# A change to a kernel

A Trainium2 kernel in Tile. Each change is traced through the code before it is run; then its result is given, and at the end why.

## The inputs

From the reference program:

~~~python
D_MODEL = 1024
BATCH = 1
SEQ = 512
DEPTH = 1
N_MEM = 256
EPS = 1e-6
ML_HEADS = 4
ML_QK_DIM = 128
ML_V_DIM = D_MODEL // ML_HEADS
ML_CHUNK = 64
ML_QK_W = ML_HEADS * ML_QK_DIM
ML_V_W = ML_HEADS * ML_V_DIM
FX_HEADS = 8
FX_HEAD_DIM = D_MODEL // FX_HEADS
FX_BLOCK = 128
FX_W = FX_HEADS * FX_HEAD_DIM
XA_HEADS = 4
XA_HEAD_DIM = D_MODEL // XA_HEADS
N_GROUPS = 4
EXPERTS_PER_GROUP = 8
N_EXPERTS = N_GROUPS * EXPERTS_PER_GROUP
TOP_K = 2
D_EXPERT = D_MODEL // 2
IN_SPLITS = (ML_QK_W, ML_QK_W, ML_V_W, ML_V_W, ML_HEADS, ML_HEADS,
             FX_W, FX_W, FX_W, FX_HEADS, D_MODEL, D_MODEL)
D_IN = 2 * ML_QK_W + 2 * ML_V_W + 2 * ML_HEADS + 3 * FX_W + FX_HEADS + 2 * D_MODEL
kernel_name = 'hybrid_mlstm_fox_hmoe_block'
_drawn_inputs = setup_inputs
def setup_inputs(seed: int = 0) -> dict:
    key = jax.random.key(seed)
    ks = jax.random.split(key, 32)
    f32 = jnp.float32
    L = DEPTH
    def nrm(k, shape, scale):
        return jax.random.normal(k, shape, f32) * scale
    def gain(k, shape):
        return 1.0 + 0.05 * jax.random.normal(k, shape, f32)
    return {
        'x': nrm(ks[0], (BATCH, SEQ, D_MODEL), 1.0),
        'mem': nrm(ks[1], (BATCH, N_MEM, D_MODEL), 1.0),
        'g_mix': gain(ks[2], (L, D_MODEL)),
        'w_in': nrm(ks[3], (L, D_MODEL, D_IN), D_MODEL ** -0.5),
        'b_ml_i': nrm(ks[4], (L, ML_HEADS), 0.1),
        'b_ml_f': jnp.linspace(3.0, 6.0, ML_HEADS, dtype=f32) + nrm(ks[5], (L, ML_HEADS), 0.1),
        'b_fx_f': jnp.linspace(1.0, 5.0, FX_HEADS, dtype=f32) + nrm(ks[6], (L, FX_HEADS), 0.1),
        'b_gate_ml': nrm(ks[7], (L, D_MODEL), 0.02),
        'b_gate_fx': nrm(ks[8], (L, D_MODEL), 0.02),
        'g_ml_head': gain(ks[9], (L, ML_V_W)),
        'w_proj_ml': nrm(ks[10], (L, ML_V_W, D_MODEL), ML_V_W ** -0.5),
        'w_proj_fx': nrm(ks[11], (L, FX_W, D_MODEL), FX_W ** -0.5),
        'w_out': nrm(ks[12], (L, D_MODEL, D_MODEL), D_MODEL ** -0.5),
        'g_xq': gain(ks[13], (L, D_MODEL)),
        'g_xmem': gain(ks[14], (L, D_MODEL)),
        'w_xq': nrm(ks[15], (L, D_MODEL, D_MODEL), D_MODEL ** -0.5),
        'w_xkv': nrm(ks[16], (L, D_MODEL, 2 * D_MODEL), D_MODEL ** -0.5),
        'w_xo': nrm(ks[17], (L, D_MODEL, D_MODEL), D_MODEL ** -0.5),
        'g_moe': gain(ks[18], (L, D_MODEL)),
        'w_rg': nrm(ks[19], (L, D_MODEL, N_GROUPS), D_MODEL ** -0.5),
        'b_rg': nrm(ks[20], (L, N_GROUPS), 0.01),
        'w_re': nrm(ks[21], (L, D_MODEL, N_EXPERTS), D_MODEL ** -0.5),
        'b_re': nrm(ks[22], (L, N_EXPERTS), 0.01),
        'w_gate': nrm(ks[23], (L, N_EXPERTS, D_MODEL, D_EXPERT), D_MODEL ** -0.5),
        'w_up': nrm(ks[24], (L, N_EXPERTS, D_MODEL, D_EXPERT), D_MODEL ** -0.5),
        'w_down': nrm(ks[25], (L, N_EXPERTS, D_EXPERT, D_MODEL), D_EXPERT ** -0.5),
        'g_final': gain(ks[26], (D_MODEL,)),
    }
def setup_inputs(seed=0):
    import zlib
    import numpy as np
    out = dict(_drawn_inputs(seed))
    spreads = {}
    factors = {'b_ml_i': 64.0,
     'b_gate_ml': 5.953,
     'b_gate_fx': 6.421,
     'g_xq': 3.392,
     'g_xmem': 4.158,
     'b_rg': 39.07,
     'b_re': 34.312,
     'g_moe': 3.833}
    for name, (base, spread) in spreads.items():
        noise = np.random.default_rng([zlib.crc32(name.encode()), seed]).standard_normal(out[name].shape)
        drawn = base * np.exp(spread * noise) if base else spread * noise
        out[name] = jnp.asarray(drawn.astype(out[name].dtype))
    for name, factor in factors.items():
        out[name] = (out[name] * factor).astype(out[name].dtype)
    return out
~~~

## The kernel

This version passes the check below. Parts that the changes do not touch are left out, as marked.

~~~python
from contextlib import ExitStack
import numpy as np
import concourse.bass as bass
import concourse.tile as tile
from concourse import bacc, bass_utils, mybir
from concourse.masks import make_identity
F32 = mybir.dt.float32
F32R = mybir.dt.float32r
BF = mybir.dt.bfloat16
F16 = mybir.dt.float16
I32 = mybir.dt.int32
U32 = mybir.dt.uint32
AF = mybir.ActivationFunctionType
OP = mybir.AluOpType
AX = mybir.AxisListType
PSUM = bass.MemoryType.PSUM
P = 128
T = 512
NB = T // P
D = 1024
KB = D // P
EPS = 1e-6
XS = 1024.0
FAR = 1.0e6
BIG = 1.0e30
ML_H, ML_DK, ML_DV = 4, 128, 256
FX_H, FX_D = 8, 128
XA_H, XA_D = 4, 256
N_MEM = 256
NG, EPG, NE = 4, 8, 32
DE = 512
CAP = 64
NPAIR = NE // 2
MAXOV = 16
# ... lines 35 to 41 stand in the diff
C_GML, C_GFX = 6160, 7184
class Ctx:
    pass
def emit(ctx, tc, a):
    nc = tc.nc
    V, S, G, TE, SP = nc.vector, nc.scalar, nc.gpsimd, nc.tensor, nc.sync
    consts = ctx.enter_context(tc.tile_pool(name="consts", bufs=1))
    dram = ctx.enter_context(tc.tile_pool(name="dram", bufs=1, space=bass.MemoryType.DRAM))
    accp = ctx.enter_context(tc.tile_pool(name="accp", bufs=4, space=PSUM))
    attp = ctx.enter_context(tc.tile_pool(name="attp", bufs=2, space=PSUM))
    small = ctx.enter_context(tc.tile_pool(name="small", bufs=8))
    def acc():
        return accp.tile([P, 512], F32, name="acc", tag="acc")
    def pss():
        return attp.tile([P, 512], F32, name="pss", tag="s")
    def pso():
        return attp.tile([P, 512], F32, name="pso", tag="o")
    def left(name, bufs=1):
        return tc.tile_pool(name=name, bufs=bufs, side="left", reuse_waits="tile")
    def right(name, bufs=1):
# ... lines 62 to 68 stand in the diff
    V.memset(mhalf, -0.5)
    zc = consts.tile([P, P], F32, name="zc")
    V.memset(zc, 0.0)
    onec = consts.tile([P, 8], F32, name="onec")
    V.memset(onec, 1.0)
    def rpow(v, n=1, p=P):
        r = small.tile([P, n], F32, name="rpow", tag="rpow")
        G.tensor_tensor(r[:p], v, mhalf[:p, 0:1].to_broadcast([p, n]), op=OP.pow)
        return r
    def mm3(out, ah, al, bh, bl, start, stop, **kw):
        TE.matmul(out, ah, bh, start=start, stop=False, **kw)
        TE.matmul(out, ah, bl, start=False, stop=False, **kw)
        TE.matmul(out, al, bh, start=False, stop=stop, **kw)
    wp = None
    wx = []
    def load_w(src, k0, nk, c0, n):
        i = wx[0] if wx else -1
        if wx:
            wx[0] += 1
        pool, nb = (wx[1], 3) if i == 0 else (wp, 3)
        raw = pool.tile([P, 1024], F32, name="wraw", tag="wraw", bufs=nb)
        SP.dma_start(raw.rearrange("p (j n) -> p j n", j=nk),
                     src[k0 * P:(k0 + nk) * P, c0:c0 + n].rearrange("(j p) n -> p j n", p=P))
        if i == 3:
            h = wx[1].tile([P, 1024], F32R, name="wh", tag="wraw", bufs=3)
            l = wx[1].tile([P, 1024], F32R, name="wl", tag="wraw", bufs=3)
        else:
            h = wp.tile([P, 1024], F32R, name="wh", tag="wh", bufs=2)
            l = wp.tile([P, 1024], F32R, name="wl", tag="wl", bufs=2)
        S.activation(h, raw, AF.Copy)
        V.tensor_sub(l, raw, h.bitcast(F32))
        return h.rearrange("p (j n) -> p j n", j=nk), l.rearrange("p (j n) -> p j n", j=nk)
    def drain(g):
        for _ in g:
            pass
    def proj_cols_g(src, c0, hh, hl, ntok, evac):
        ps = [acc(), acc()]
        for k0 in range(0, KB, 4):
            wh, wl = load_w(src, k0, 4, c0, 256)
            for c in range(2):
                for j in range(4):
                    kb = k0 + j
# ... lines 111 to 115 left out
    def proj_cols(*args):
        drain(proj_cols_g(*args))
    class Rows:
        def __init__(self, src, c0, hh, hl, nb, evac):
            self.a = src, c0, hh, hl, nb, evac
            self.ps = [acc() for _ in range(nb // 2)]
        def load(self, k0):
            return load_w(self.a[0], k0, 4, self.a[1], 256)
        def block(self, k0, w, tb):
            _, _, hh, hl, _, _ = self.a
            o = self.ps[tb // 2][:, (tb % 2) * 256:(tb % 2 + 1) * 256]
            ts = slice(tb * P, (tb + 1) * P)
            for j in range(4):
                kb = k0 + j
                mm3(o, hh[kb][:, ts], hl[kb][:, ts], w[0][:, j], w[1][:, j], kb == 0 and tb % 2 == 0,
                    kb == KB - 1 and tb % 2 == 1, skip_group_check=True)
                yield
        def half(self, k0):
            w = self.load(k0)
            for tb in range(self.a[4]):
                yield from self.block(k0, w, tb)
        def done(self):
            for b in range(self.a[4] // 2):
                self.a[5](2 * b, 2, self.ps[b].rearrange("p (b n) -> p b n", b=2))
        def loads(self):
            self.ws = [self.load(k0) for k0 in (0, 4)]
        def of_block(self, tb):
            for h in range(2):
                yield from self.block(4 * h, self.ws[h], tb)
            self.a[5](tb, 1, self.ps[tb // 2].rearrange("p (b n) -> p b n", b=2)[:, tb % 2:tb % 2 + 1])
    def proj_rows(*args):
        r = Rows(*args)
        drain(r.half(0))
        drain(r.half(4))
        r.done()
    def split(h, l, src, scale=None):
        if scale is None:
            S.activation(h, src, AF.Copy)
# ... lines 154 to 157 left out
    def rstd_of(src, pool, n=D):
        junk = pool.tile([P, n], F32, name="junk", tag="junk")
        ss = small.tile([P, 1], F32, name="ss", tag="ss")
        S.activation(junk, src, AF.Square, accum_out=ss)
# ... lines 162 to 168 left out
    def norm_t(src, gb, pool, hh, hl, tb):
# ... lines 170 to 172 left out
        for j0 in range(0, KB, 4):
            pt = pss()
            for j in range(4):
                TE.transpose(pt[:, j * P:(j + 1) * P], xn[:, (j0 + j) * P:(j0 + j + 1) * P], ident)
            ptv = pt.rearrange("p (j t) -> p j t", j=4)
# ... lines 178 to 180 left out
    wp = ctx.enter_context(left("wp"))
# ... lines 182 to 189 left out
    with left("px") as px:
        xts = []
        for tb in range(NB):
            xts.append(px.tile([P, D], F32, name="xt", tag="xt", bufs=4))
# ... lines 194 to 196 left out
        for tb in range(NB):
# ... lines 198 to 204 left out
    def transpose_rows(dst, rows, n):
        pt = pss()
# ... lines 207 to 212 left out
    def gates():
        with left("pg") as pg:
# ... lines 215 to 228 left out
            cs = pg.tile([12, T], F32, name="cs")
# ... lines 230 to 244 left out
    at = s_at.enter_context(left("at"))
# ... lines 246 to 254 left out
    def qk_evac(store, scale=None):
        def f(c, ps):
            h = at.tile([P, T], F32R, name="qkh", tag="qkh" + store[0], bufs=3)
            l = at.tile([P, T], F32R, name="qkl", tag="qkl" + store[0], bufs=3)
            split(h, l, ps, scale)
            store[1].append((h, l))
# ... lines 261 to 295 left out
    def ml_head(hd, q, k, v, th):
# ... lines 297 to 314 left out
        for tb in range(NB):
# ... lines 316 to 323 left out
            ss = small.tile([P, 1], F32, name="hss", tag="hss")
# ... lines 325 to 334 left out
        for c in range(2):
            pt = pso()
# ... lines 337 to 351 left out
    def fx_head(hd, q, k, v, v0):
        bc = bc_row(4 + hd)
        ph, pl = ptile()
        for tb in range(NB):
# ... lines 356 to 371 left out
            pt = pso()
# ... lines 373 to 377 left out
        for sb in range(NB):
            b0 = 4 * sb if sb < 3 else 11
            b1 = 3 * sb + 4
# ... lines 381 to 407 left out
    def done_ml(nb, th, ps):
        V.scalar_tensor_tensor(A[nb], th, 1.0, ps, op0=OP.add, op1=OP.mult)
# ... lines 410 to 418 left out
    x1p = ctx.enter_context(left("x1p"))
    X1a = x1p.tile([P, NB, D], F32, name="x1")
    X1 = [X1a[:, tb] for tb in range(NB)]
    for tb in range(NB):
        SP.dma_start(X1[tb], a["x"][tb * P:(tb + 1) * P, :])
    s_mg = ExitStack()
    mgp = s_mg.enter_context(left("mg"))
    MG = [(mgp.tile([P, T], F32R, name=f"mgh{i}"), mgp.tile([P, T], F32R, name=f"mgl{i}"))
          for i in range(KB)]
    def done_fx(nb, th, ps):
        V.scalar_tensor_tensor(th, th, 1.0, ps, op0=OP.add, op1=OP.mult)
# ... lines 430 to 434 left out
    r2 = ExitStack()
    kvp = r2.enter_context(right("kv"))
    KT = [(kvp.tile([P, N_MEM], F32R, name=f"kth{i}"), kvp.tile([P, N_MEM], F32R, name=f"ktl{i}"))
          for i in range(KB)]
    VM = (kvp.tile([P, 2, D], F32R, name="vmh"), kvp.tile([P, 2, D], F32R, name="vml"))
    def resid_rows(src, hs, hl_, c):
        def ev(tb, n, ps):
            x = X1a[:, tb:tb + n, c * 256:(c + 1) * 256]
            V.tensor_add(x, x, ps)
        return Rows(src, c * 256, hs, hl_, NB, ev)
    xnp = r2.enter_context(right("xn"))
    XH = xnp.tile([P, KB, T], F32R, name="XH")
    XL = xnp.tile([P, KB, T], F32R, name="XL")
# ... lines 448 to 452 left out
    for b in range(2):
        mt = mp.tile([P, D], F32, name="mt", tag="mt", bufs=1)
        SP.dma_start(mt, a["mem"][b * P:(b + 1) * P, :])
        norm_t(mt, gxm, mp, MH, ML, b)
    mh = [MH[:, k] for k in range(KB)]
    mlo = [ML[:, k] for k in range(KB)]
    for c in range(4):
        rw = resid_rows(a["w_out"], [m[0] for m in MG], [m[1] for m in MG], c)
        if c < 3:
            drain(rw.half(0))
            drain(rw.half(4))
            rw.done()
        else:
            rw.loads()
# ... lines 467 to 473 stand in the diff
          for i in range(KB)]
    with right("xq") as xq:
        gxq = bcast_vec(xq, a["g_xq"], "gxq")
        for tb in range(NB):
            norm_t(X1[tb], gxq, xq, XH, XL, tb)
    for c in range(4):
        def ek(i, ps, c=c):
            split(KT[2 * c + i][0], KT[2 * c + i][1], ps)
        proj_cols(a["w_xkv"], c * 256, mh, mlo, N_MEM, ek)
    for c in range(4):
        def ev(b, n, ps, c=c):
            split(VM[0][:, b:b + n, c * 256:(c + 1) * 256], VM[1][:, b:b + n, c * 256:(c + 1) * 256], ps)
        proj_rows(a["w_xkv"], D + c * 256, mh, mlo, 2, ev)
    sm_.close()
    xh = [XH[:, k] for k in range(KB)]
    xl = [XL[:, k] for k in range(KB)]
    oth, otl = [o[0] for o in OT], [o[1] for o in OT]
    sc = XA_D ** -0.5
    with right("xa") as xa, tc.manual_schedule(engines={mybir.EngineType.PE}):
        PTX = [(xa.tile([P, 2, T], F32R, name=f"pxh{i}"), xa.tile([P, 2, T], F32R, name=f"pxl{i}"))
               for i in range(2)]
        def q_proj(hd, qs):
            def eq(i, ps):
# ... lines 497 to 499 left out
                qs.append((h, l))
            return proj_cols_g(a["w_xq"], hd * 256, xh, xl, T, eq)
        def xa_head(hd, qs, fill):
            ph, pl = PTX[hd % 2]
            pts = [pso(), pso()]
            ws = {}
            def scores(tb):
                ts = slice(tb * P, (tb + 1) * P)
                s = pss()
# ... lines 509 to 511 left out
                mx = small.tile([P, 1], F32, name="mx", tag="mx")
                V.reduce_max(mx, s[:, :N_MEM], axis=AX.X)
                V.tensor_scalar(mx, mx, -sc, None, op0=OP.mult)
                sm = small.tile([P, 1], F32, name="sm", tag="sm")
                w = xa.tile([P, N_MEM], F32, name="xw", tag="xw", bufs=3)
                S.activation(w, s[:, :N_MEM], AF.Exp, bias=mx[:, 0:1], scale=sc, accum_out=sm)
                V.reciprocal(sm, sm)
                V.tensor_scalar(w, w, sm[:, 0:1], None, op0=OP.mult)
                ws[tb] = w
            def turn(tb):
                for m in range(2):
                    TE.transpose(pts[m][:, tb * P:(tb + 1) * P], ws[tb][:, m * P:(m + 1) * P], ident)
            scores(0)
            scores(1)
            fill(3)
            turn(0)
            scores(2)
            fill(3)
            turn(1)
            scores(3)
            fill(3)
            turn(2)
            fill(3)
            turn(3)
            for m in range(2):
                split(ph[:, m], pl[:, m], pts[m])
            fill(99)
            for c in range(2):
                o = pss()
                cs = slice(hd * 256 + c * P, hd * 256 + (c + 1) * P)
                for m in range(2):
                    mm3(o, VM[0][:, m, cs], VM[1][:, m, cs], ph[:, m], pl[:, m], m == 0, m == 1)
                split(OT[2 * hd + c][0], OT[2 * hd + c][1], o)
        qs = []
        drain(q_proj(0, qs))
        rows_o = []
        for hd in range(XA_H):
# ... lines 549 to 551 left out
            else:
                def first_halves():
                    for c in range(2):
                        rows_o.append(resid_rows(a["w_xo"], oth, otl, c))
                        yield from rows_o[c].half(0)
                g, per = first_halves(), 2
            def fill(n, g=g, per=per):
                for _ in range(n * per):
                    if next(g, "end") == "end":
                        return
            xa_head(hd, qs, fill)
            qs = nq
        for rw in rows_o:
            drain(rw.half(4))
            rw.done()
    r2.close()
# ... lines 568 to 605 stand in the diff
    G.iota(c.iot, pattern=[[1, T]], base=0, channel_multiplier=0, allow_small_or_imprecise_dtypes=True)
    c.iot64 = rc.tile([P, P], F32, name="iot64")
    G.iota(c.iot64.rearrange("p (a b) -> p a b", a=2), pattern=[[0, 2], [1, 64]], base=0, channel_multiplier=0,
           allow_small_or_imprecise_dtypes=True)
    c.tokn = rc.tile([P, NB], F32, name="tokn")
    G.iota(c.tokn, pattern=[[P, NB]], base=-2 * T, channel_multiplier=1, allow_small_or_imprecise_dtypes=True)
    c.wparts = rc.tile([P, NB, 2, 3], BF, name="wparts")
    c.onesb = rc.tile([P, P], BF, name="onesb")
    V.memset(c.onesb, 1.0)
    c.before = rc.tile([P, P], BF, name="before")
    G.affine_select(c.before, c.onesb, pattern=[[1, P]], compare_op=OP.is_gt, fill=0.0, base=0,
                    channel_multiplier=-1)
    c.Eb = rc.tile([P, NB, 2, NE], BF, name="eb")
    c.Ab = rc.tile([P, NB, NE], BF, name="ab")
    c.rk = rc.tile([P, NB, 2], F32, name="rk")
    c.R = rc.tile([P, NB, 2, P], F16, name="R")
    c.wf = rc.tile([P, NB, 2], F32, name="wf")
    c.gs = rc.tile([P, NB], F32, name="gs")
    c.dv = rc.tile([P, NB], F32, name="dv")
    c.pts = []
    c.code = rc.tile([P, NB, NE], F32, name="code")
    c.G0 = rc.tile([P, NB, P], F16, name="G0")
    c.GA = rc.tile([P, NB, P], F16, name="GA")
    c.tokf = rc.tile([P, NPAIR], F32, name="tokf")
    c.wsl = rc.tile([P, NPAIR], F32, name="wsl")
    return c
def moe(ctx, tc, a, X2, dram, small, acc, pss, pso, left, right, ident, rpow, wp, c, mraw):
    nc = tc.nc
    V, S, G, TE, SP = nc.vector, nc.scalar, nc.gpsimd, nc.tensor, nc.sync
    rc, iot, Eb, Ab, rk, tokf, wsl = c.pool, c.iot, c.Eb, c.Ab, c.rk, c.tokf, c.wsl
    c.XN = mraw.tile([P, 2, NB, D], F16, name="xn16", tag="xn16", bufs=1)
    def hits(out, tmp, code, tb, n=P):
        V.tensor_scalar(tmp[:, tb, :n], iot[:, :n], code[:, 0:1], None, op0=OP.is_equal)
        return V.scalar_tensor_tensor(out[:, tb, :n], iot[:, :n], code[:, 1:2], tmp[:, tb, :n],
                                        op0=OP.is_equal, op1=OP.add).ins
# ... lines 641 to 677 stand in the diff
        i8 = rc.tile([P, 2, 2, 8], U32, name="i8", tag="i8", bufs=1)
        for i in range(2):
            V.max(m8[:, i, 0], lg[:, i, 0:8])
        for i in range(2):
            V.max_index(i8[:, i, 0], m8[:, i, 0], lg[:, i, 0:8])
        gi = rc.tile([P, 2, 1], F32, name="gi", tag="gi", bufs=1)
        V.tensor_copy(gi, i8[:, :, 0, 0:1])
        oh = rc.tile([P, 2, NG], F32, name="oh", tag="oh", bufs=1)
        V.tensor_tensor(oh, iot[:, None, :NG].to_broadcast([P, 2, NG]), gi.to_broadcast([P, 2, NG]), op=OP.is_equal)
        ex = rc.tile([P, 2, NG, EPG], F32, name="ex", tag="ex", bufs=1)
        V.tensor_mul(ex, lg[:, :, 8:].rearrange("p i (g e) -> p i g e", g=NG),
                     oh[:, :, :, None].to_broadcast([P, 2, NG, EPG]))
        es = rc.tile([P, 2, EPG], F32, name="es", tag="es", bufs=1)
        V.reduce_sum(es, ex.rearrange("p i g e -> p i e g"), axis=AX.X)
# ... lines 692 to 695 left out
        idf = ids[h] = rc.tile([P, 2, 2], F32, name="idf", tag="idf", bufs=2)
        V.tensor_copy(idf, i8[:, :, 1, 0:2])
        V.scalar_tensor_tensor(idf, gi.to_broadcast([P, 2, 2]), float(EPG), idf, op0=OP.mult, op1=OP.add)
        V.tensor_tensor(Eb[:, bs], iot[:, None, None, :NE].to_broadcast([P, 2, 2, NE]),
                        idf[:, :, :, None].to_broadcast([P, 2, 2, NE]), op=OP.is_equal)
        V.tensor_add(Ab[:, bs], Eb[:, bs, 0], Eb[:, bs, 1])
    def place(h):
        bs, idf = slice(2 * h, 2 * h + 2), ids[h]
        pr = pso()
        for i in range(2):
            tb = 2 * h + i
            for t2 in range(tb + 1):
                TE.matmul(pr[:, i * NE:(i + 1) * NE], c.before if t2 == tb else c.onesb, Ab[:, t2],
                          start=t2 == 0, stop=t2 == tb)
        jk = rc.tile([P, 2, 2, NE], F32, name="jk", tag="jk", bufs=1)
        V.tensor_mul(jk, Eb[:, bs], pr[:, :2 * NE].rearrange("p (i e) -> p i e", i=2)[:, :, None, :]
                     .to_broadcast([P, 2, 2, NE]))
        V.reduce_sum(rk[:, bs], jk, axis=AX.X)
        cd = rc.tile([P, 2, 2], F32, name="cd", tag="cd", bufs=1)
        V.tensor_scalar(cd, rk[:, bs], CAP - 0.5, FAR, op0=OP.is_gt, op1=OP.mult)
# ... lines 716 to 722 stand in the diff
        rf = small.tile([P, 2, 2], F32, name="rf", tag="rf")
        V.tensor_scalar(rf, rk[:, bs], -FAR, None, op0=OP.add)
        V.tensor_mul(jk, Eb[:, bs], rf[:, :, :, None].to_broadcast([P, 2, 2, NE]))
        V.scalar_tensor_tensor(c.code[:, bs], jk[:, :, 0], FAR, jk[:, :, 1], op0=OP.add, op1=OP.add)
        Vj = rc.tile([P, 2, 2, NE], F16, name="Vj", tag="Vj", bufs=1)
        V.tensor_tensor(c.R[:, bs], c.iot64[:, None, None, :].to_broadcast([P, 2, 2, P]),
                        rk[:, bs, :, None].to_broadcast([P, 2, 2, P]), op=OP.is_equal)
        if not slots:
            slots.append(acc())
        for i in range(2):
            tb = 2 * h + i
            V.tensor_scalar(Vj[:, i], Eb[:, tb], c.tokn[:, tb:tb + 1], None, op0=OP.mult)
            for j in range(2):
                TE.matmul(slots[0][:, :NE], c.R[:, tb, j], Vj[:, i, j], start=(tb == 0 and j == 0),
                          stop=(tb == NB - 1 and j == 1))
# ... lines 738 to 749 stand in the diff
    def first(h):
        if not c.pts:
            c.pts += [pss(), pss()]
        for g, pt in enumerate(c.pts):
            for i in range(4):
                for j in range(4):
# ... lines 756 to 763 stand in the diff
    def __init__(self, *args):
        self.args = args
        (self.ctx, self.tc, self.a, _, _, _, _, _, _, _, self.right, _, _, self.wp, _, self.mraw) = args
        self.mr2 = None
        self.got = {}
        self.order = []
        for p in range(NPAIR):
            e0, e1 = 2 * p, 2 * p + 1
            for w0, w1 in ((0, 1), (1, 0)):
                for h in range(2):
                    self.order += [(e0, w0, h), (e1, w1, h)]
                if w0 == 0 and p:
# ... lines 776 to 786 left out
    def piece(self, src, w, h, kind):
        r, n = ((4, DE), (4, DE), (2, D))[w]
        src = src[:, h * r:(h + 1) * r]
        if kind in "mr":
            pool, nb = (self.mraw, NRAW) if kind == "m" else (self.mr2, 2)
            t = pool.tile([P, r, n], F32, name="mw", tag="mw", bufs=nb)
# ... lines 793 to 795 left out
        for i in range(2):
            t = self.wp.tile([P, r // 2, n], F32, name="mw" + kind, tag="w" + kind, bufs=2)
# ... lines 798 to 800 left out
    def load(self, n):
        for self.n in range(self.n, min(n, len(self.order))):
            e, w, h = self.order[self.n]
            self.got[e, w, h] = self.piece(self.source(e, w), w, h, RING[self.n % len(RING)])
            self.n += 1
    def rows(self, e, w):
        return [*self.got[e, w, 0], *self.got[e, w, 1]]
    def run(self):
        self.mr2 = self.ctx.enter_context(self.right("mr2"))
        run_experts(self, *self.args)
def run_experts(ex, ctx, tc, a, X2, dram, small, acc, pss, pso, left, right, ident, rpow, wp, c, mraw):
    nc = tc.nc
    V, S, G, TE, SP = nc.vector, nc.scalar, nc.gpsimd, nc.tensor, nc.sync
    iot, iot64, Eb, Ab, rk, tokf, wsl = c.iot, c.iot64, c.Eb, c.Ab, c.rk, c.tokf, c.wsl
    wf, onesb = c.wf, c.onesb
    sg = ctx.enter_context(left("sg"))
    gfin = sg.tile([P, D], F32, name="gfin")
    G.dma_start(gfin, a["g_final"].to_broadcast([P, D]))
    def weights():
        wpt = c.wparts
        dn = sg.tile([P, NB], F32, name="dn")
        V.scalar_tensor_tensor(dn, c.dv, 1.0, c.gs, op0=OP.add, op1=OP.mult)
# ... lines 823 to 831 left out
        for tb in range(NB):
# ... lines 833 to 846 left out
        for tb in range(NB):
# ... lines 848 to 860 left out
    def stationary(G_, g, n=P, pt=None):
        st = sg.tile([P, 4, n], F32, name="st", tag="st", bufs=4)
        if pt is None:
            pt = pss()
            for j in range(4):
                for i in range(2 * NB):
                    TE.matmul(pt[:, j * n:(j + 1) * n], c.XN[:, i % 2, i // 2, (4 * g + j) * P:(4 * g + j + 1) * P],
                              G_[:, i // 2, :n], start=i == 0, stop=i == 2 * NB - 1)
        V.tensor_mul(st, pt[:, :4 * n].rearrange("p (j t) -> p j t", j=4),
                     c.gsc[:, 4 * g:4 * g + 4, None].to_broadcast([P, 4, n]))
        return st
    def slots_of(p):
        G_ = sg.tile([P, NB, P], F16, name="G", tag="G", bufs=2)
        for tb in range(NB):
            for i in range(2):
                e = 2 * p + i
                G.tensor_scalar(G_[:, tb, i * 64:i * 64 + 64], iot[:, :64], c.code[:, tb, e:e + 1], None,
                                op0=OP.is_equal)
        return G_
    def half(h):
        return slice(h * CAP, (h + 1) * CAP)
    def gate_up(sts, ws, ps):
        for ph in range(2):
            for k in range(KB):
                for h, w in enumerate(ws):
                    i = (ph + h) % 2
                    TE.matmul(ps[i][half(h)], sts[k // 4][:, k % 4, half(h)], w[i][k], start=k == 0, stop=k == KB - 1)
                yield
    def act(ps, r):
        gl = sg.tile([P, DE], F32, name="gl", tag="gl", bufs=1)
        ul = sg.tile([P, DE], F32, name="ul", tag="ul", bufs=1)
        S.activation(gl[:r], ps[0][:r], AF.Silu)
        V.tensor_mul(ul[:r], ps[1][:r], gl[:r])
        return ul
    def turned(ul, r):
        pt = pss()
        for j in range(4):
            TE.transpose(pt[:, j * r:(j + 1) * r], ul[:r, j::4], ident[:r, :r])
        hT = sg.tile([P, 4, r], F32, name="hT", tag="hT", bufs=1)
        S.activation(hT, pt[:, :4 * r].rearrange("p (j t) -> p j t", j=4), AF.Copy)
        return hT
    def down(hT, ws, o):
        for j in range(4):
            for x in range(2):
                for h, w in enumerate(ws):
                    n = (x + h) % 2
                    TE.matmul(o[n][half(h)], hT[:, j, half(h)], w[j][:, n * 512:(n + 1) * 512],
                              start=j == 0, stop=j == 3)
                yield
    def weigh(o, wcol, k=P):
        yh = wp.tile([P, D], F32R, name="yh", tag="wraw", bufs=3)
        yl = wp.tile([P, D], F32R, name="yl", tag="wraw", bufs=3)
        for n in range(2):
            c = slice(n * 512, (n + 1) * 512)
            S.activation(yh[:k, c], o[n][:k], AF.Copy, scale=wcol)
            V.scalar_tensor_tensor(yl[:k, c], o[n][:k], wcol, yh[:k, c].bitcast(F32), op0=OP.mult, op1=OP.subtract)
        return yh, yl
    def places(tokcol, k=P):
        C = sg.tile([P, T], F32R, name="C", tag="C", bufs=2)
        G.tensor_scalar(C[:k], iot[:k], tokcol, None, op0=OP.is_equal)
        return C
    def combine(yh, yl, C, k=P, banks=(pss, pso)):
        for tb in range(NB):
            ts = slice(tb * P, (tb + 1) * P)
            for n in range(2):
                c = slice(n * 512, (n + 1) * 512)
                o = banks[tb % len(banks)]()
                TE.matmul(o, C[:k, ts], yh[:k, c], start=True, stop=False)
                TE.matmul(o, C[:k, ts], yl[:k, c], start=False, stop=True)
                V.tensor_add(X2[tb][:, c], X2[tb][:, c], o)
                yield
    def advance(g, n=99):
        for _ in range(n):
            if g is None or next(g, "end") == "end":
# ... lines 935 to 941 stand in the diff
            ps = [acc(), acc()]
            gu = gate_up(sts, [(ex.rows(e, 0), ex.rows(e, 1)) for e in es], ps)
            if p + 1 < NPAIR:
                G_ = slots_of(p + 1)
            C = places(tokf[:, p:p + 1])
            advance(gu, 4)
            cb = None
            if before:
                hT = turned(before[0], P)
            advance(gu, 4)
            if before:
                o = [pso(), pso()]
# ... lines 954 to 961 left out
            if p + 1 < NPAIR:
                nst.append(stationary(G_, 0))
# ... lines 964 to 966 left out
            if p + 1 < NPAIR:
                nst.append(stationary(G_, 1))
            advance(cb, 4)
            before = act(ps, P), es, C
            sts = nst
        hT = turned(before[0], P)
        o = [pso(), pso()]
        advance(down(hT, [ex.rows(e, 2) for e in before[1]], o))
        C = before[2]
# ... lines 976 to 978 left out
    with tc.If(n_ov > 0):
        with left("ov") as ov:
# ... lines 981 to 984 left out
            for tb in range(NB):
                for j in range(2):
                    jk = ov.tile([P, NE], F32, name="ojk", tag="ojk", bufs=2)
                    bs = small.tile([P, 1], F32, name="obs", tag="obs")
                    V.scalar_tensor_tensor(jk, base, 1.0, Eb[:, tb, j], op0=OP.mult, op1=OP.mult, accum_out=bs)
                    r1 = rk[:, tb, j:j + 1]
                    q = small.tile([P, 1], F32, name="oq", tag="oq")
                    V.tensor_scalar(q, r1, CAP - 0.5, None, op0=OP.is_gt)
                    for k in range(2, T // CAP):
                        V.scalar_tensor_tensor(q, r1, k * CAP - 0.5, q, op0=OP.is_gt, op1=OP.add)
                    rr = small.tile([P, 1], F32, name="orr", tag="orr")
                    V.scalar_tensor_tensor(rr, q, -float(CAP), r1, op0=OP.mult, op1=OP.add)
                    ok = small.tile([P, 1], F32, name="ook", tag="ook")
                    V.tensor_scalar(ok, q, 0.5, None, op0=OP.is_gt)
                    n1 = small.tile([P, 1], F32, name="on1", tag="on1")
                    V.scalar_tensor_tensor(n1, q, -1.0, bs, op0=OP.add, op1=OP.add)
# ... lines 1001 to 1006 left out
                    N1 = ov.tile([P, MAXOV], BF, name="oN", tag="oN", bufs=2)
# ... lines 1008 to 1013 left out
                    first, last = tb + j == 0, tb + j == NB
# ... lines 1015 to 1023 left out
            le = ov.tile([P, MAXOV, NE], BF, name="ole")
            V.tensor_tensor(le, inc[:, None, :].to_broadcast([P, MAXOV, NE]),
                            iot[:, :MAXOV, None].to_broadcast([P, MAXOV, NE]), op=OP.is_le)
            ef = ov.tile([P, MAXOV], F32, name="oef")
            V.reduce_sum(ef, le, axis=AX.X)
# ... lines 1029 to 1031 left out
            with tc.For_i(0, n_ov, 1) as it:
                e = nc.values_load(ei[0:1, bass.ds(it, 1)], min_val=0, max_val=NE - 1,
                                   engines=[mybir.EngineType.SP])
                ws = [sum((ex.piece(ex.source(e, w, True), w, h, "m") for h in range(2)), []) for w in range(3)]
# ... lines 1036 to 1038 left out
                for tb in range(NB):
                    c.hits(c.G0, c.GA, ocode[:, tb], tb, CAP)
                V.tensor_scalar(ocode, ocode, -float(CAP), None, op0=OP.add)
                ps = [acc(), acc()]
                advance(gate_up([stationary(c.G0, g, CAP) for g in range(2)], [ws[:2]], ps))
                hT = turned(act(ps, CAP), CAP)
                o = [acc(), acc()]
                advance(down(hT, [ws[2]], o))
                yy = weigh(o, tk[:, 1:2], CAP)
                advance(combine(*yy, places(tk[:, 0:1], CAP), CAP, (pss,)))
    cb = combine(*weigh(o_last, wsl[:, NPAIR - 1:NPAIR]), C, banks=(acc,))
    ss = small.tile([P, NB], F32, name="fss", tag="fss")
    for tb in range(NB):
        advance(cb, 2)
        junk = wp.tile([P, D], F32, name="fj", tag="wh", bufs=2)
        S.activation(junk, X2[tb], AF.Square, accum_out=ss[:, tb:tb + 1])
        v = small.tile([P, 1], F32, name="vv", tag="vv")
        G.tensor_scalar(v, ss[:, tb:tb + 1], 1.0 / D, EPS, op0=OP.mult, op1=OP.add)
        r = rpow(v)
        V.scalar_tensor_tensor(X2[tb], X2[tb], r[:, 0:1], gfin, op0=OP.mult, op1=OP.mult)
        SP.dma_start(a["out"][tb * P:(tb + 1) * P, :], X2[tb])
_NAMES = ["x", "mem", "g_mix", "w_in", "w_gates", "gbias", "vecs", "w_proj_ml", "w_proj_fx",
          "w_out", "g_xq", "g_xmem", "w_xq", "w_xkv", "w_xo", "w_r", "b_r", "w_gate", "w_up",
          "w_down", "g_final"]
def kernel(x, mem, g_mix, w_in, b_ml_i, b_ml_f, b_fx_f, b_gate_ml, b_gate_fx, g_ml_head, w_proj_ml,
           w_proj_fx, w_out, g_xq, g_xmem, w_xq, w_xkv, w_xo, g_moe, w_rg, b_rg, w_re, b_re, w_gate,
           w_up, w_down, g_final):
    f = lambda v: np.asarray(v)
    col = lambda v: f(v).reshape(KB, P).T
    w_in = f(w_in)[0]
    wg = np.zeros((D, 36), np.float32)
    wg[:, 0:4] = w_in[:, 3076:3080]
    wg[:, 4:12] = w_in[:, 6152:6160]
    wg[:, 32:36] = w_in[:, 3072:3076]
    gb = np.zeros((36, 1), np.float32)
    gb[0:4, 0] = f(b_ml_f)[0]
    gb[4:12, 0] = f(b_fx_f)[0]
    gb[32:36, 0] = f(b_ml_i)[0]
    wr = np.concatenate([f(w_rg)[0], np.zeros((D, 8 - NG), np.float32), f(w_re)[0]], axis=1)
# ... lines 1078 to 1088 stand in the diff
    }
    arrs = {k: np.ascontiguousarray(v) for k, v in arrs.items()}
    nc = bacc.Bacc("TRN2", target_bir_lowering=False, num_devices=1)
    aps = {}
    for n in _NAMES:
        aps[n] = nc.dram_tensor(n, arrs[n].shape, F32, kind="ExternalInput").ap()
    aps["out"] = nc.dram_tensor("out", (T, D), F32, kind="ExternalOutput").ap()
    with tile.TileContext(nc, schedule_with_timeline_sim=True) as tc, ExitStack() as ctx:
        emit(ctx, tc, aps)
    r = bass_utils.run_bass_kernel_spmd(nc, [arrs], core_ids=[0])
    return np.asarray(r.results[0]["out"]).reshape(1, T, D)
~~~

## The check

Each version is built for the chip and then run in the instruction-level simulator with its race detector on. The run must end, and the outputs must be finite and agree with the reference within bounds. A version can fail by a data race, a semaphore race, a deadlock, NaN or inf, wrong values, a read of memory that it has not written, or a refusal by the build. The simulator fills memory that was never written with NaN and refuses most reads of bytes that still belong to an earlier tile. Tile gives a tile its slot at its first write; tiles of one tag take their slots in the order in which the code first writes them, while other ready work may be reordered; a deadlock over slots is found when the kernel is built. The race detector takes semaphore waits and drains, with what follows from them, as order. Queue order serves between TensorE's matmuls and transposes, except in the row-tile case below; on another engine it does not order a compute instruction's write after an earlier compute instruction's read, whatever the distance. It also counts as data races, when nothing orders them, two engines on one PSUM bank and 32-partition quadrant, reads included; two matmuls from different row tiles of one tiling mode into one bank and quadrant; and two Pool instructions in which different Q7 cores both read or both write the same 16 partitions, the cores being counted from each operand's start partition. A wait on an engine's compute instruction covers its earlier compute instructions. Most reads of SBUF or PSUM bytes last written under another tensor's name are refused, padding included.

## Change 1, to the kernel above

~~~diff
--- before.py
+++ after.py
@@ -35,7 +35,8 @@
 NRAW = 10
 RING = "m m m m m m m m m h l r r m".split()
 NAHEAD = 11
-ROUT = "w0 w1 T0 w2 T1 w34 L0 T2 w3 L1 T3 C0 X0 X1 L2 L3 C1 K0 X2 X3 K1 G0 G1 N0 N1"
+ROUT = ("a0 a1 t00 a2 t01 l00 a3 t02 l01 b0 t03 l02 b1 l03 b2 b3 e s0 s1 w0 t10 s2 s3 w1 r0 t11 l10 w2 r1 t20 l11 X0 "
+        "w3 r2 t21 l20 g0 X1 r3 t22 l21 g1 C0 t23 l22 l23 K0 g2 g3 C1 X2 K1 X3 G0 G1")
 NR = 8 + NE
 C_MLQ, C_MLK, C_MLV, C_MLO = 0, 512, 1024, 2048
 C_FXQ, C_FXK, C_FXV = 3080, 4104, 5128
@@ -62,7 +63,7 @@
         return tc.tile_pool(name=name, bufs=bufs, side="right", reuse_waits="tile")
     ident = consts.tile([P, P], F32, name="ident")
     make_identity(nc, ident)
-    colsv = consts.tile([P, 32], F32, name="colsv")
+    colsv = consts.tile([P, 40], F32, name="colsv")
     gbias = consts.tile([36, 1], F32, name="gbias")
     hb = consts.tile([P, 16], F32, name="hb")
     mhalf = consts.tile([P, 1], F32, name="mhalf")
@@ -467,7 +468,7 @@
             for tb in range(NB):
                 drain(rw.of_block(tb))
     s_mg.close()
-    rt_ = router_consts(ctx, nc, a, left, colsv[:, 24:32])
+    rt_ = router_consts(ctx, nc, a, left, colsv[:, 24:40])
     s_ot = ExitStack()
     otp = s_ot.enter_context(left("ot"))
     OT = [(otp.tile([P, T], F32R, name=f"oth{i}"), otp.tile([P, T], F32R, name=f"otl{i}"))
@@ -568,38 +569,33 @@
     mraw = ctx.enter_context(right("mraw"))
     wx[:] = [0, s_ot.enter_context(left("wx"))]
     router, experts = moe(ctx, tc, a, X1, dram, small, acc, pss, pso, left, right, ident, rpow, wp, rt_, mraw)
-    rw = resid_rows(a["w_xo"], oth, otl, 2)
-    drain(rw.half(0))
-    drain(rw.half(4))
-    rw.done()
-    rw = resid_rows(a["w_xo"], oth, otl, 3)
-    rw.loads()
-    experts.load(NAHEAD)
-    with tc.manual_schedule(engines={mybir.EngineType.PE}):
-        fill = [rw.of_block(tb) for tb in range(NB)]
-        def go(g, n=99):
-            for _ in range(n):
-                if next(g, "end") == "end":
-                    return
+    rw2, rw3 = (resid_rows(a["w_xo"], oth, otl, c) for c in (2, 3))
+    with tc.manual_schedule(engines={mybir.EngineType.PE, mybir.EngineType.DVE, mybir.EngineType.Activation}):
+        rw2.loads()
+        rw3.loads()
+        experts.load(NAHEAD)
         for w in ROUT.split():
-            if w[0] == "w":
-                go(fill[int(w[1])], int(w[2:] or 99))
-            elif w[0] == "N":
-                with tc.issue_after(router[-1].after_v):
-                    router["N"](int(w[1]))
+            n = [int(x) for x in w[1:]]
+            if w[0] in "ab":
+                drain(rw2.block(4 * "ab".index(w[0]), rw2.ws["ab".index(w[0])], n[0]))
+            elif w == "e":
+                rw2.done()
+            elif w[0] == "w":
+                drain(rw3.of_block(n[0]))
             else:
-                router[w[0]](int(w[1]))
+                router[w[0]](*n)
     s_ot.close()
     experts.run()
 def router_consts(ctx, nc, a, left, gcol):
     V, S, G, TE, SP = nc.vector, nc.scalar, nc.gpsimd, nc.tensor, nc.sync
     c = Ctx()
     rc = c.pool = ctx.enter_context(left("rc"))
-    c.gsc = rc.tile([P, KB], F32, name="gsc")
-    V.tensor_scalar(c.gsc, gcol, 1.0 / XS, None, op0=OP.mult)
+    gs2 = rc.tile([P, 2, KB], F32, name="gsc")
+    V.tensor_scalar(gs2, gcol.rearrange("p (a j) -> p a j", a=2), 1.0 / XS, None, op0=OP.mult)
+    c.gsc = gs2[:, 0]
     c.wr = rc.tile([P, KB, NR], F32, name="wr")
     SP.dma_start(c.wr, a["w_r"])
-    V.tensor_mul(c.wr, c.wr, c.gsc[:, :, None].to_broadcast([P, KB, NR]))
+    V.tensor_mul(c.wr, c.wr, gs2[:, 1, :, None].to_broadcast([P, KB, NR]))
     c.br = rc.tile([P, NR], F32, name="br")
     G.dma_start(c.br, a["b_r"].to_broadcast([P, NR]))
     c.iot = rc.tile([P, T], F32, name="iot")
@@ -641,37 +637,53 @@
     c.hits = hits
     slots, tTs = [], []
     sq, lgs, m8s, ids = {}, {}, {}, {}
-    def turn(tb):
+    ss = rc.tile([P, NB, 2], F32, name="ss")
+    READY = ((0, 4), (4, 6), (6, 8))
+    def turned(stage, tb):
         if not tTs:
-            tTs.append(mraw.tile([P, 2, KB, P], F32, name="rsc", tag="mw", bufs=NRAW))
-        tT = tTs[0][:, tb % 2]
-        for j0 in range(0, KB, 4):
-            pt = pss()
-            for j in range(4):
-                TE.transpose(pt[:, j * P:(j + 1) * P], X2[tb][:, j0 + j::KB], ident)
-            ptv = pt.rearrange("p (j t) -> p j t", j=4)
-            if j0 == 0:
-                S.activation(tT[:, j0:j0 + 4], ptv, AF.Copy)
-            else:
-                V.tensor_copy(tT[:, j0:j0 + 4], ptv)
-        ss = small.tile([P, 1], F32, name="ss", tag="ss")
-        S.activation(c.XN[:, 0, tb].bitcast(BF), X2[tb], AF.Square, accum_out=ss)
+            tTs.append(mraw.tile([P, 4, 4, P], F32, name="rsc", tag="mw", bufs=NRAW))
+        k0, k1 = READY[stage]
+        if stage == 0:
+            return tTs[0][:, tb]
+        return tTs[0][:, 2 * stage - 2 + tb // 2, tb % 2 * 2:tb % 2 * 2 + 2]
+    def turn(stage, tb):
+        k0, k1 = READY[stage]
+        n = k1 - k0
+        pt = pss()
+        for j in range(n):
+            TE.transpose(pt[:, j * P:(j + 1) * P], X2[tb][:, (k0 + j) * P:(k0 + j + 1) * P], ident)
+        ptv = pt[:, :n * P].rearrange("p (j t) -> p j t", j=n)
+        if stage == 2:
+            V.tensor_copy(turned(stage, tb), ptv)
+        else:
+            S.activation(turned(stage, tb), ptv, AF.Copy)
+    lp = []
+    def logits(stage, tb):
+        if not lp:
+            lp.append(pso())
+        k0, k1 = READY[stage]
+        for k in range(k0, k1):
+            TE.matmul(lp[0][:, tb * NR:(tb + 1) * NR], turned(stage, tb)[:, k - k0], c.wr[:, k],
+                      start=k == 0 and tb == 0, stop=k == KB - 1 and tb == NB - 1, skip_group_check=True)
+    def squares(tb, cs=slice(0, 6 * P), i=0):
+        S.activation(c.XN[:, 0, tb, cs].bitcast(BF), X2[tb][:, cs], AF.Square, accum_out=ss[:, tb, i:i + 1])
+    def rstd(tb):
+        squares(tb, slice(6 * P, D), 1)
         v = small.tile([P, 1], F32, name="vv", tag="vv")
-        V.tensor_scalar(v, ss, 1.0 / (D * XS * XS), EPS / (XS * XS), op0=OP.mult, op1=OP.add)
+        V.tensor_scalar(v, ss[:, tb, 0:1], ss[:, tb, 1:2], D * EPS, op0=OP.add, op1=OP.add)
+        V.tensor_scalar(v, v, 1.0 / (D * XS * XS), None, op0=OP.mult)
         sq[tb] = rpow(v)
     def parts(tb):
-        xh, xl = (c.XN[:, i, tb].rearrange("p (j q) -> p q j", j=KB) for i in range(2))
-        xv = X2[tb].rearrange("p (q j) -> p q j", j=KB)
-        c.after_s = S.activation(xh, xv, AF.Copy, scale=sq[tb][:, 0:1]).ins
+        xh, xl = (c.XN[:, i, tb].rearrange("p (j q) -> p j q", j=KB) for i in range(2))
+        xv = X2[tb].rearrange("p (q j) -> p j q", j=KB)
+        S.activation(xh, xv, AF.Copy, scale=sq[tb][:, 0:1])
         V.scalar_tensor_tensor(xl, xv, sq[tb][:, 0:1], xh, op0=OP.mult, op1=OP.subtract)
-    def logits(tb):
+    def scaled(tb):
         h, i = tb // 2, tb % 2
         if i == 0:
             lgs[h] = rc.tile([P, 2, NR], F32, name="lg", tag="lg", bufs=2)
-        lp = pso()
-        for k in range(KB):
-            TE.matmul(lp[:, :NR], tTs[0][:, i, k], c.wr[:, k], start=k == 0, stop=k == KB - 1)
-        V.scalar_tensor_tensor(lgs[h][:, i], lp[:, :NR], sq[tb][:, 0:1], c.br, op0=OP.mult, op1=OP.add)
+        V.scalar_tensor_tensor(lgs[h][:, i], lp[0][:, tb * NR:(tb + 1) * NR], sq[tb][:, 0:1], c.br,
+                               op0=OP.mult, op1=OP.add)
     def choose(h):
         lg, bs = lgs[h], slice(2 * h, 2 * h + 2)
         m8 = m8s[h] = rc.tile([P, 2, 2, 8], F32, name="m8", tag="m8", bufs=2)
@@ -716,7 +728,7 @@
         V.tensor_add(cd, cd, rk[:, bs])
         V.scalar_tensor_tensor(cd, idf, float(CAP), cd, op0=OP.mult, op1=OP.add)
         for tb in (2 * h, 2 * h + 1):
-            c.after_v = c.hits(c.G0, c.GA, cd[:, tb % 2], tb)
+            hits(c.G0, c.GA, cd[:, tb % 2], tb)
     def numbers(h):
         bs = slice(2 * h, 2 * h + 2)
         jk = rc.tile([P, 2, 2, NE], F32, name="jk", tag="jk", bufs=1)
@@ -738,12 +750,9 @@
             ngm = small.tile([P, 2], F32, name="ngm", tag="ngm")
             S.activation(ngm, m8s[h][:, i, :, 0], AF.Copy, scale=-1.0)
             ge = rc.tile([P, NG], F32, name="ge", tag="ge", bufs=1)
-            gl_ = S.activation(ge, lgs[h][:, i, :NG], AF.Exp, bias=ngm[:, 0:1], accum_out=c.gs[:, tb:tb + 1])
-            last = S.activation(c.dv[:, tb:tb + 1], m8s[h][:, i, 1, 1:2], AF.Exp, bias=ngm[:, 1:2])
+            S.activation(ge, lgs[h][:, i, :NG], AF.Exp, bias=ngm[:, 0:1], accum_out=c.gs[:, tb:tb + 1])
+            S.activation(c.dv[:, tb:tb + 1], m8s[h][:, i, 1, 1:2], AF.Exp, bias=ngm[:, 1:2])
         if h:
-            warm = small.tile([P, 1], F32, name="warm", tag="warm")
-            with tc.issue_after(gl_.ins), tc.issue_after(last.ins):
-                S.activation(warm, c.gs[:, 0:1], AF.Silu)
             for i in range(2):
                 rw = slice(i * 64, i * 64 + 64)
                 V.tensor_scalar(tokf[rw], slots[0][rw, i:NE:2], 2.0 * T, None, op0=OP.add)
@@ -756,8 +765,8 @@
                     tb, k = 2 * h + i // 2, 4 * g + j
                     TE.matmul(pt[:, j * P:(j + 1) * P], c.XN[:, i % 2, tb, k * P:(k + 1) * P], c.G0[:, tb],
                               start=h + i + j == 0, stop=h == 1 and i + j == 6, skip_group_check=True)
-    router = dict(G=first, T=turn, X=parts, L=logits, C=choose, K=place, N=numbers)
-    router[-1] = c
+    router = dict(G=first, X=parts, C=choose, K=place, t=turn, l=logits, s=squares, r=rstd, g=scaled)
+    c.numbers = numbers
     experts = Experts(ctx, tc, a, X2, dram, small, acc, pss, pso, left, right, ident, rpow, wp, c, mraw)
     return router, experts
 class Experts:
@@ -935,7 +944,10 @@
                 return
     ex.load(len(ex.order))
     with tc.manual_schedule(engines={mybir.EngineType.PE}):
-        sts = [stationary(c.G0, g, pt=c.pts[g]) for g in range(2)]
+        with tc.manual_schedule(engines={mybir.EngineType.DVE, mybir.EngineType.Activation}):
+            sts = [stationary(c.G0, g, pt=c.pts[g]) for g in range(2)]
+            for h in range(2):
+                c.numbers(h)
         before = None
         for p in range(NPAIR):
             es = (2 * p, 2 * p + 1)
@@ -1078,11 +1090,12 @@
     arrs = {
         "x": f(x)[0], "mem": f(mem)[0], "g_mix": f(g_mix), "w_in": w_in,
         "w_gates": wg.reshape(KB, P, 36).transpose(1, 0, 2), "gbias": gb,
-        "vecs": np.concatenate([col(g_ml_head), col(b_gate_ml), col(b_gate_fx), f(g_moe).reshape(P, KB)], axis=1),
+        "vecs": np.concatenate([col(g_ml_head), col(b_gate_ml), col(b_gate_fx), f(g_moe).reshape(P, KB),
+                                col(g_moe)], axis=1),
         "w_proj_ml": f(w_proj_ml)[0], "w_proj_fx": f(w_proj_fx)[0], "w_out": f(w_out)[0],
         "g_xq": f(g_xq), "g_xmem": f(g_xmem), "w_xq": f(w_xq)[0], "w_xkv": f(w_xkv)[0],
         "w_xo": f(w_xo)[0],
-        "w_r": wr.reshape(P, KB, NR),
+        "w_r": wr.reshape(KB, P, NR).transpose(1, 0, 2),
         "b_r": np.concatenate([f(b_rg), np.full((1, 8 - NG), -3.0e38, np.float32), f(b_re)], axis=1),
         "w_gate": f(w_gate)[0], "w_up": f(w_up)[0], "w_down": f(w_down)[0],
         "g_final": f(g_final)[None],
~~~

### Trace

1. The hunks in order:
   - ROUT gets new tokens.
   - `colsv` grows from 32 to 40 columns, and router_consts receives `colsv[:, 24:40]`.
   - The emit block now builds rw2 and rw3 together. It calls `rw2.loads()`, `rw3.loads()` and `experts.load(NAHEAD)` inside a manual schedule of PE, DVE and Activation, then walks ROUT.
   - `gsc` becomes `gs2` [P,2,KB], and `c.wr` is scaled by its half 1.
   - turn, logits and rstd are cut into stages. One tT tile [P,4,4,P] (tag mw) serves all of them, and one `pso` bank holds all logits.
   - place calls `hits` directly. numbers loses its warm Silu and moves into run_experts.
   - `vecs` and `w_r` change layout on the host.

2. The column layout comes next. `vecs` holds 8+8+8+8+8 = 40 columns. Columns 24:32 are g_moe reshaped (P,KB), so g[p*8+j], which fits XN columns j*128+q taken from X2 column q*8+j. Columns 32:40 are `col(g_moe)`, so g[k*128+p], which fits transposes of contiguous columns (k0+j)*P. `w_r` is now [p,k] = row k*128+p. The two halves agree. The DMA that fills `colsv` is in left-out lines; its source and destination both have 40 columns if it takes the whole tile.

3. In the xh view, "p (j q) -> p j q" against X2 "p (q j) -> p j q" gives element (j,q) = XN[j*128+q] = X2[q*8+j]. That is the old mapping with its loops swapped, and the values are unchanged.

4. The tT tile holds 4*4*128*4 B = 8 KiB, and the old one held 2*8*128*4 B = 8 KiB. Stage 0 writes [tb, 0:4]. Stage 1 writes [tb//2, 2*(tb%2) : +2], which falls in rows 0 and 1. Stage 2 writes rows 2 and 3. `t10` comes after `l00`, and `t20` overwrites row 2 after `l02`. These are tracked write-after-read dependencies, and the writer stands later in the code. No stage overwrites data that a later logits call still needs.

5. PSUM banks: rw2 and rw3 take all four `acc` banks. `pss` serves the turns two at a time, and `c.pts` takes both at G0, after t23. `lp` holds one `pso` from l00 to g3. K0 uses the other, and K1 comes after g3. The numbers call takes an `acc` after w3, when rw2 and rw3 are done. No bank shortage appears here.

6. The weight slots under the new order come next. `wx[:] = [0, ...]` stands just before, so the four loads get i = 0, 1, 2, 3:
   - i=0 (rw2, k0=0): raw in the wx pool, `h`/`l` in wp tags `wh`/`wl`, bufs=2, slot A.
   - i=1 (rw2, k0=4): raw in wp, `h`/`l` in slot B.
   - i=2 (rw3, k0=0): `h = wp.tile(... tag="wh", bufs=2)`. This is the third tile of a two-slot tag.
   - i=3: `h`, `l` in the wx pool.

   Earlier xa tiles of the tag are free once `rw.half(4)` has run. The third `wh` tile therefore needs the i=0 `wh` tile released.

7. Which instructions release the i=0 `wh` tile? Beside the `V.tensor_sub` of its own split, its readers are the matmuls of `rw2.block(0, rw2.ws[0], tb)`, tokens a0, a1, a2 and a3. The last is a3. In the old code `drain(rw.half(0))` and `drain(rw.half(4))` for rw 2 stood before `rw.loads()` for rw 3, so every reader came first. That precedence is what the hunk removes: all four loads now stand before token a0.

8. Can the i=2 split simply wait while the rest goes on? Its first write is `S.activation(h, raw, AF.Copy)` on Activation, and it is inside the manual schedule that lists Activation. In written order Activation has split i=0, i=1, i=2, i=3, then the copy of `t00`. PE has a0, a1, t00, a2, t01, l00, a3.
   - l00 reads `turned(0, 0)`, written by `S.activation(turned(stage, tb), ptv, AF.Copy)` (stage 0 is not 2).
   - That copy stands behind the i=2 split on Activation.
   - The i=2 split waits for the release of slot A, which needs a3.
   - a3 stands behind l00 on PE.

   The four edges close a cycle: split 2 → a3 → l00 → copy t00 → split 2.

9. Is there an escape? For i=2 the test `i == 3` is false, so the wx pool is not used. PE cannot lift a3 over l00, because PE is in manual order too. Activation is in manual order too, so a blocked split blocks all behind it. The split of `l` on DVE (`V.tensor_sub`, tag `wl`, two slots) has the same need. A manual schedule that did not hold Activation's order would avoid the cycle; its purpose and its use for PE point to held order.

10. The token list deserves a count as well. Stage 0 has t00 to t03 and l00 to l03. Stage 2 has t20 to t23 and l20 to l23. Stage 1 (k = 4, 5) has only t10, t11, l10 and l11; t12, t13, l12 and l13 are absent. The logits for tb 2 and 3 would lack 256 of the 1024 contraction columns, and experts for tokens 256 to 511 would be chosen wrongly. With `start` only at k=0, tb=0, those NR columns still hold finite partial sums. This would give wrong values if the kernel ran.

11. The remaining places: `squares` covers 0:768 after token e, and rstd adds 768:1024 after w of that block. `ss` columns 0 and 1 are both written before the `tensor_scalar`. The XN half 0 used as junk is overwritten by X after r. The sum (s0+s1+D*EPS)/(D*XS*XS) equals the old expression.

12. Weighing: two faults are seen. The slot cycle is met when the kernel is built, before any value is computed, and it follows from the written order alone. The missing stage-1 tokens would show only in a run. The forecast is that the build should find the deadlock over `wh`; wrong values are the fallback should Activation's order prove loose.

Verdict before the run: it deadlocks (chance of passing: 2 in 100).

### Result

The version deadlocked.

~~~text
DeadlockException: Deadlock detected!
Tile wh_7217 (needed by I-7219, InstActivation from kernel.py::99) is waiting for a slot of tag 'wh' (without tag= or offset=, a tile's tag is its name) of pool 'wp' (bufs=2); all of that tag's slots are held by wh_7205, wh_7211.
If the tiles on a line above must be live at the same time, raise bufs= for their tag or give some of them another tag.
  line 1109, in kernel: with tile.TileContext(nc, schedule_with_timeline_sim=True) as tc, ExitStack() as ctx:
~~~

## Trying a fix

Steps 6 to 8 found it: wh_7217 is load i=2, I-7219 at line 99 its Activation split, and wh_7205 and wh_7211 are loads 0 and 1. All four pairs need room before a0. Step 10's missing stage-1 tokens also need restoring.

~~~diff
--- before.py
+++ after.py
@@ -37,5 +37,5 @@
 NAHEAD = 11
 ROUT = ("a0 a1 t00 a2 t01 l00 a3 t02 l01 b0 t03 l02 b1 l03 b2 b3 e s0 s1 w0 t10 s2 s3 w1 r0 t11 l10 w2 r1 t20 l11 X0 "
-        "w3 r2 t21 l20 g0 X1 r3 t22 l21 g1 C0 t23 l22 l23 K0 g2 g3 C1 X2 K1 X3 G0 G1")
+        "t12 w3 r2 l12 t13 t21 l13 l20 g0 X1 r3 t22 l21 g1 C0 t23 l22 l23 K0 g2 g3 C1 X2 K1 X3 G0 G1")
 NR = 8 + NE
 C_MLQ, C_MLK, C_MLV, C_MLO = 0, 512, 1024, 2048
@@ -91,7 +91,8 @@
         SP.dma_start(raw.rearrange("p (j n) -> p j n", j=nk),
                      src[k0 * P:(k0 + nk) * P, c0:c0 + n].rearrange("(j p) n -> p j n", p=P))
-        if i == 3:
-            h = wx[1].tile([P, 1024], F32R, name="wh", tag="wraw", bufs=3)
-            l = wx[1].tile([P, 1024], F32R, name="wl", tag="wraw", bufs=3)
+        if i in (2, 3):
+            pool = wx[1] if i == 2 else wp
+            h = pool.tile([P, 1024], F32R, name="wh", tag="wraw", bufs=3)
+            l = pool.tile([P, 1024], F32R, name="wl", tag="wraw", bufs=3)
         else:
             h = wp.tile([P, 1024], F32R, name="wh", tag="wh", bufs=2)
~~~

Load 2's pair joins raw 0 in the three `wx` slots. Load 3's pair takes the `wp` `wraw` slots of raws 1 and 2, freed by earlier splits, beside raw 3. No split then waits for a3. The added turns write row 1 after l01 and l03's predecessors in order, so all logits are complete. No space is added. Left-out lines of the expert loads and the moved `numbers` could still hide a fault. Chance of passing: 77 in 100.

The patched version passed the check.

The run confirms both edits together: the build orders all four loads and the values agree; neither edit was run alone, and the patched version was not run on a chip. It cures the fault and keeps the early loads, but the last pair holds two `wp` `wraw` slots until token `w3`. Moving `rw3.loads()`, with `experts.load(NAHEAD)` behind it, to after `a3` might also serve; that was not run. The forecast's "before a0" is stricter than needed: with the loads where they stand, the room must be there before the Activation copy of `t00`, since `l00` needs that copy and `a3` stands behind `l00`. Of the stage-0 logits calls only `l01` reads row 1, so its read is the one that the added turns must follow.

## Why change 1 failed

The rule, stated under the check, is that a tile takes its slot at its first write and tiles of one tag are first written in code order. A held engine order then makes one blocked write block everything written after it on that engine. Before the change, `drain(rw.half(0))` and `drain(rw.half(4))` stood ahead of `rw3`'s loads, and the manual schedule listed PE alone.

The tokens have a rule too: each block's logits need all three stages of `READY`.

On a chip. The build stops while the instructions are being ordered, so no program exists and nothing reaches a chip.

The trace in hindsight. The forecast was right. Steps 6 to 8 decided it, and their recount holds. Step 9 took held Activation order partly from the schedule's purpose; the deadlock agrees with it. Step 2 left the `colsv` DMA open, in left-out lines; the patched version keeps that layout and its values agree.

Step 10's missing tokens are a second fault in the printed list. Its effect was not run, since the build stopped first. The patched version has all four tokens.

To carry over. When loads are hoisted ahead of their consumers inside a manual schedule, count the tiles of each tag against `bufs` and find the last reader that frees a slot. Check that no instruction before that reader waits on work queued behind the blocked write. When work is cut into stages by a token list, count the tokens of every stage.
